# A change to a kernel

A Trainium2 kernel in Tile. Each change is traced through the code before it is run; then its result is given, and at the end why.

## The inputs

From the reference program:

~~~python
D_MODEL = 1024
BATCH = 1
SEQ = 1024
DEPTH = 2
DEC_BATCH = 1
DEC_SEQ = 64
PAST_LEN = 256
CHUNK = 64
HEAD_DIM = 64
A_HEADS = 4
A_BAND_CHUNKS = 8
A_REL_MAX = 128
A_REL_SIZE = (CHUNK - 1) + A_REL_MAX + 1
MLA_HEADS = 4
MLA_Q_RANK = 256
MLA_KV_RANK = 256
MLA_NOPE = 128
MLA_ROPE = 64
MLA_V = 128
SB_HEADS = 4
Q_BLOCK = 128
K_BLOCK = 128
Q_GROUPS = 8
BIG_POS = 2 ** 30
D_FF = 4 * D_MODEL
ROPE_THETA = 10000.0
EPS = 1e-6
NEG = -1e30
A_W = A_HEADS * HEAD_DIM
MLA_W = MLA_HEADS * MLA_V
SB_W = SB_HEADS * HEAD_DIM
MIX_W = A_W + MLA_W + SB_W
IN_COLS = 3 * A_W + MLA_Q_RANK + MLA_KV_RANK + MLA_ROPE + 3 * SB_W
kernel_name = "hybrid_chunkband_mla_stickbreak_stream_step"
_first_inputs = setup_inputs
_narrow_inputs = setup_inputs
~~~

The reference program's inputs, by name, type and shape:

~~~text
x_prompt: float32 [1, 1024, 1024]
x_sample: float32 [1, 64, 1024]
cache_a_k: float32 [2, 1, 256, 4, 64]
cache_a_v: float32 [2, 1, 256, 4, 64]
cache_mla_ckv: float32 [2, 1, 256, 256]
cache_mla_krope: float32 [2, 1, 256, 64]
cache_sb_k: float32 [2, 1, 256, 4, 64]
cache_sb_v: float32 [2, 1, 256, 4, 64]
g_mix: float32 [2, 1024]
w_in: float32 [2, 1024, 2112]
g_cq: float32 [2, 256]
g_ckv: float32 [2, 256]
w_uq: float32 [2, 256, 4, 192]
w_ukv: float32 [2, 256, 4, 256]
a_rel_bias: float32 [2, 4, 192]
g_out_a: float32 [2, 256]
g_out_mla: float32 [2, 512]
g_out_sb: float32 [2, 256]
w_out: float32 [2, 1024, 1024]
g_ffn: float32 [2, 1024]
w_up: float32 [2, 1024, 4096]
w_down: float32 [2, 4096, 1024]
g_final: float32 [1024]
~~~

## The kernel

This version passes the check below. Parts that the changes do not touch are left out, as marked.

~~~python
from contextlib import ExitStack
import numpy as np
import concourse.bass as bass
import concourse.tile as tile
from concourse import mybir
F32 = mybir.dt.float32
F32R = mybir.dt.float32r
BF16 = mybir.dt.bfloat16
AF = mybir.ActivationFunctionType
ALU = mybir.AluOpType
AX = mybir.AxisListType
PSUM = bass.MemoryType.PSUM
DRAM = bass.MemoryType.DRAM
DEPTH = 2
TP = 1024
TS = 64
T = TP + TS
# ... lines 18 to 20 left out
NKT = 11
CH = [(0, 384), (384, 384), (768, 320)]
KCH = [(0, 448), (448, 448), (896, 448)]
# ... lines 24 to 54 stand in the diff
class Kern:
    def __init__(self, tc, a):
        self.tc, self.nc, self.a = tc, tc.nc, a
    def pool(self, es, name, bufs=1, space=None, side="left"):
        kw = {} if space is None else dict(space=space)
        if space is not DRAM:
            kw["reuse_waits"] = "tile"
        if space is None:
            kw["side"] = side
        return es.enter_context(self.tc.tile_pool(name=name, bufs=bufs, **kw))
    def dma(self, out, in_):
        if in_.dtype == F32R:
            out, in_ = out.bitcast(F32), in_.bitcast(F32)
        return self.nc.sync.dma_start(out=out, in_=in_)
    def tt(self, out, a, b, op, eng=None):
# ... lines 70 to 104 stand in the diff
        ps = mm.tile([128, 512], F32, name="mm", tag="mm")[:, :n]
# ... lines 106 to 112 stand in the diff
            for k in range(8):
                hi, lo = at(H, 0, k, o, n), at(H, 1, k, o, n)
                g = self.gains[:, gcol + k:gcol + k + 1]
# ... lines 116 to 122 stand in the diff
            if rT is not None:
                ps = mm.tile([128, 512], F32, name="mm", tag="mm")[:, :6]
                nc.vector.memset(ps, 1.0)
                for i in range(3):
                    w = min(128, n - 128 * i)
                    for j in range(2):
                        nc.tensor.matmul(ps[:w, 2 * i:2 * i + 2], sh[:, j, 128 * i:128 * i + w], self.ones[:, 0:2],
                                         start=j == 0, stop=j == 1)
                self.rstd(rT[:, 6 * c:6 * c + 6], ps, 1024)
        return rs
    def norm_split(self, srcs, n, D, gcol, mm, hi, lo, done=None):
        nc = self.nc
        r = self.nt.tile([128, CW], F32, name="nr", tag="nr")[:, :n]
        self.rfeat(r, self.squares(srcs, n), D, mm)
        for k, x in enumerate(srcs):
            h = self.nt.tile([128, CW], F32, name="nh", tag="nsq", bufs=2)[:, :n]
            nc.vector.scalar_tensor_tensor(h, x, self.gains[:, gcol + k:gcol + k + 1], r, op0=ALU.mult, op1=ALU.mult)
            if hi:
                nc.scalar.copy(hi(k), h)
                self.lo(lo(k), h, hi(k))
            if done:
                done(k, h)
    def mm3(self, ps, whi, wlo, rhs, nk, n, first=True, last=True):
        nc = self.nc
        for k in range(nk):
            nc.tensor.matmul(ps, whi(k), rhs(0, k), start=first and k == 0, stop=False)
# ... lines 149 to 198 stand in the diff
        self.drain(l)
        self.queue.append((u, st))
    def drain(self, l):
        while self.queue:
            u, st = self.queue.pop(0)
            self.output(l, *u, *st)
    def values(self, l, grp):
# ... lines 206 to 211 stand in the diff
        nc, a = self.nc, self.a
        o, n = self.cols(i)
        ps = self.mm.tile([128, 512], F32, name="mm", tag="mm")
# ... lines 215 to 218 left out
        raw = self.vraw()
# ... lines 220 to 233 left out
        sp = self.stg.tile([128, 2 * CW], F32R, name="vsp", tag="split")[:, :512]
        sp = sp.rearrange("p (h l d) -> p h l d", h=4, l=2)
# ... lines 236 to 249 left out
    def krope(self, l):
        nc, a = self.nc, self.a
        hi, lo = self.weight(a["w_kr"][l], 8, 128)
        for (o, n), r in zip(CH, self.rmix):
            ps = self.proj(hi, lo, o, n)
            cs = self.stg.tile([128, CW], F32, name="cs", tag="raw")[:, :n]
            self.dma(cs, a["rope_k"][:, o:o + n])
            y = self.stg.tile([128, CW], F32, name="ky", tag="raw")[:, :n]
            self.tt(y, ps, r[:, :n], ALU.mult)
            self.tt(y, y, cs, ALU.mult, nc.gpsimd)
            nc.scalar.copy(cs[0:64], y[64:128])
            self.tt(y[0:64], y[0:64], cs[0:64], ALU.add)
            m = min(n, TP - o)
            self.dma(a["p_kr"][l, :, o:o + m], y[0:64, :m])
            if m < n:
                self.dma(a["s_kr"][l], y[0:64, m:n])
            sp = self.stg.tile([128, 2, CW], F32R, name="split", tag="split")[:, 0, :n]
            self.stack(sp, y)
# ... lines 268 to 273 stand in the diff
        self.stack(sp, raw)
        self.dma(self.scr["kr"][:, TP:TP + PAST], sp)
    def stack(self, sp, y):
        self.nc.scalar.copy(sp[0:64], y[0:64])
        self.lo(sp[64:128], y[0:64], sp[0:64])
    def Hx(self, j, k, o, n):
        return at(self.H, j, k, o, n)
    def proj(self, hi, lo, o, n):
        ps = self.mm.tile([128, 512], F32, name="mm", tag="mm")[:, :n]
        self.mm3(ps, lambda k: hi[:, k], lambda k: lo[:, k], lambda j, k: self.Hx(j, k, o, n), 8, n)
        return ps
    def ft_tile(self, l, name, t):
        nc, a = self.nc, self.a
        idx = {"qc": 0, "kc": 2, "cq": 4, "ckv": 6, "qa": 8, "ka": 10}[name] + t
        hi, lo = self.early.pop((l, name, t), None) or self.weight(a["w_ft"][l, idx], 8, 128)
        rows = slice(t * 128, t * 128 + 128)
        for (o, n), r in zip(CH, self.rmix):
            ps = self.proj(hi, lo, o, n)
            raw = self.stg.tile([128, CW], F32, name="raw", tag="raw")[:, :n]
            sp = self.stg.tile([128, 2, CW], F32R, name="split", tag="split")
            if name[0] == "q":
                sc = -0.125 if name == "qc" else 0.125
                nc.vector.scalar_tensor_tensor(raw, ps, sc, r[:, :n], op0=ALU.mult, op1=ALU.mult)
# ... lines 297 to 302 stand in the diff
            self.lo(sp[:, 1, :n], raw, sp[:, 0, :n], nc.gpsimd)
            dst = self.scr["k" + name[1]]
            m = min(n, TP - o)
# ... lines 306 to 312 left out
            if m < n:
                self.dma(dst[rows, :, TP + PAST:], sp[:, :, m:n])
                if name == "kc":
# ... lines 316 to 321 stand in the diff
            self.dma(raw, a["c_" + name][l, t])
            nc.scalar.copy(sp[:, 0], raw)
            self.lo(sp[:, 1], raw, sp[:, 0], nc.gpsimd)
            self.dma(self.scr["k" + name[1]][rows, :, TP:TP + PAST], sp)
            if name == "ka":
                self.dma(a["s_ak"][l, t, :, 0:192], raw[:, 64:PAST])
    def latent(self, l, name):
        nc, a = self.nc, self.a
        idx = {"cq": 4, "ckv": 6}[name]
        ws = [self.weight(a["w_ft"][l, idx + t], 8, 128) for t in range(2)]
        for (o, n), r in zip(CH, self.rmix):
            x = self.cp.tile([128, 2, CW], F32, name="lat", tag="P")
            for t in range(2):
                self.tt(x[:, t, :n], self.proj(*ws[t], o, n), r[:, :n], ALU.mult)
            m = min(n, TP - o)
            sp = [self.stg.tile([128, 2, CW], F32R, name="lsp", tag="split") for _ in range(2)]
            def done(k, h):
                dst = self.scr[name][:, k]
                if name == "cq":
                    self.dma(dst[:, :, o:o + n], sp[k][:, :, :n])
                    return
                self.dma(dst[:, :, o:o + m], sp[k][:, :, :m])
                self.dma(a["p_ckv"][l, k, :, o:o + m], h[:, :m])
                if m < n:
                    self.dma(dst[:, :, TP + PAST:], sp[k][:, :, m:n])
                    self.dma(a["s_ckv"][l, k], h[:, m:n])
# ... lines 348 to 353 stand in the diff
        self.qp = self.pool(es, "qp", 3, side="right")
        self.sp = self.pool(es, "sp", 2, side="right")
        self.cp = self.pool(es, "cp", 4, side="right")
# ... lines 357 to 365 stand in the diff
            return self.KV[kind, h]
        s = {"sb": "c", "a": "a"}[kind]
        K = self.kp.tile([128, KT], F32R, name="K", tag="K")
# ... lines 369 to 375 left out
    def load_q(self, name, h, t0, n, Q=None):
        if Q is None:
            Q = self.qp.tile([128, 2, 256], F32R, name="Q", tag="Q")
# ... lines 379 to 381 left out
    def scores(self, l, kind, h, g):
# ... lines 383 to 393 left out
        if kind == "mla":
            K, V = self.mla_kv[h]
            qq = self.sp.tile([128, 2, 2, 256], F32R, name="qq", tag="s")
            Q = self.load_q("qr", h, t0, tn, qq[:, 1])
            qn = qq[:, 0]
            self.dma(qn[:, :, :tn], self.scr["qn"][:, h, :, t0:t0 + tn])
        else:
            K, V = self.head_kv(kind, h)
            Q = self.load_q({"sb": "qc", "a": "qa"}[kind], h, t0, tn)
        P = []
# ... lines 404 to 412 stand in the diff
                sts += [(qn[:, 0, qo:qo + m], Kn[:, 0]), (qn[:, 0, qo:qo + m], Kn[:, 1]),
                        (qn[:, 1, qo:qo + m], Kn[:, 0])]
                K2 = Kr
            else:
                K2 = K
# ... lines 418 to 435 stand in the diff
        nc = self.nc
        items = {}
        for ti, (qo, m, blocks, i) in enumerate(tiles):
            for bi, (j, c, w) in enumerate(blocks):
# ... lines 440 to 449 left out
        packs.append(cur)
        O = self.mm.tile([128, 512], F32, name="O", tag="mm")
        total = sum(len(p) for p in packs)
        done = 0
# ... lines 454 to 460 stand in the diff
                    m = tiles[ti][1]
                    nc.tensor.transpose(tp[:w, cc:cc + m], P[ti][:, bi * 128:bi * 128 + w],
                                        self.cst[:m, C_ID:C_ID + m])
# ... lines 464 to 470 stand in the diff
                out = O[:, qo:qo + n]
                if kind == "mla":
# ... lines 473 to 493 left out
        acc = self.acc[kind == "mla"][r0:r1, t0:t0 + tn]
        if h == 0:
            nc.scalar.activation(acc, ob[r0:r1, :tn], AF.Square)
        else:
            sq = self.op.tile([128, 256], F32, name="osq", tag="oh")[r0:r1, :tn]
            nc.scalar.activation(sq, ob[r0:r1, :tn], AF.Square)
            self.tt(acc, acc, sq, ALU.add, nc.gpsimd)
# ... lines 501 to 525 stand in the diff
        return self.biases[l, h]
    def softmax(self, S, m, W, i, kind, l, h):
        nc = self.nc
        if kind == "a":
# ... lines 530 to 576 stand in the diff
        self.kr = self.p3.tile([128, KT], F32R, name="krs")
        self.dma(self.kr, self.scr["kr"])
        for o, n in ((0, 512), (512, 512), (TP + PAST, TS)):
            self.dma(ckv[:, :, :, o:o + n], self.scr["ckv"][:, :, :, o:o + n])
        raw = self.cp.tile([128, 2, 512], F32, name="cckv", tag="P")[:, :, :PAST]
        self.dma(raw, a["c_ckv"][l])
# ... lines 583 to 592 stand in the diff
            h = 2 * pr + hh
            kn = KN[:, hh]
            for o, n in KCH:
                ps = self.mm.tile([128, 512], F32, name="mm", tag="mm")[:, :n]
                self.mm3(ps, lambda k: uk[0][:, 2 * h + k], lambda k: uk[1][:, 2 * h + k],
# ... lines 598 to 603 stand in the diff
            n = 128 if j < 10 else 64
            o = 128 * j
            ps = self.mm.tile([128, 512], F32, name="mm", tag="mm")[:n, :256]
            for k in range(2):
                st = [ckv[:, k, s, o:o + n] for s in range(2)]
                nc.tensor.matmul(ps, st[0], uv[0][:, 2 * pr + k], start=k == 0, stop=False)
                nc.tensor.matmul(ps, st[0], uv[1][:, 2 * pr + k], start=False, stop=False)
# ... lines 611 to 616 stand in the diff
        self.mm = mm = self.pool(ex, "mm3", 8, PSUM)
        with ExitStack() as es:
            OH = self.hpool_tile("oh")
            opl = self.pool(es, "opl", 2, side="right")
            orp = self.pool(es, "orp", 2, side="right")
            for o, n in CH:
                self.dma(x[:, :, o:o + n], (self.scr["x"] if l else a["x"])[:, :, o:o + n])
                for gi, (k0, k1, accs) in enumerate(((6, 8, self.acc[0][0:64]), (0, 2, self.acc[0][64:128]),
                                                     (2, 6, self.acc[1]))):
                    p0, p1 = ((0, 64), (64, 128), (0, 128))[gi]
                    sh = self.nt.tile([128, 2, CW], F32R, name="nsh", tag="nsh")[p0:p1, :, :n]
# ... lines 628 to 631 left out
                    for k in range(k0, k1):
                        ob = opl.tile([128, CW], F32, name="ol", tag="ol", bufs=4)[:, :n]
                        self.dma(ob, self.scr["o"][:, k, o:o + n])
                        g = G_OUT + 8 * l + k
                        nc.vector.scalar_tensor_tensor(ob, ob, self.gains[:, g:g + 1], r, op0=ALU.mult, op1=ALU.mult)
                        nc.scalar.copy(at(OH, 0, k, o, n), ob)
                        self.lo(at(OH, 1, k, o, n), ob, at(OH, 0, k, o, n), nc.gpsimd)
            self.wx = self.pool(es, "wxo", 1, side="right")
            self.ft_pass(lambda d: a["w_out"][l, d], 8, x, lambda j, k, o, n: at(OH, j, k, o, n), mm)
    def phase3(self, l, last, ex):
# ... lines 642 to 671 stand in the diff
                    self.mm3(ps, lambda k: hi[:, k], lambda k: lo[:, k], lambda j, k: rhs(j, k, o, n), nk, n)
                    self.tt(x[:, d, o:o + n], ps, x[:, d, o:o + n], ALU.add)
# ... lines 674 to 681 left out
    def ffn_block(self, l, b, x, H, rs, up, tp, mm):
        nc, a = self.nc, self.a
        U = []
        for f in range(4):
            hi, lo = self.weight(a["w_up"][l, 4 * b + f], 8, 128)
            pss = [mm.tile([128, 512], F32, name="mm", tag="mm") for _ in CH]
# ... lines 688 to 693 left out
            for ps, r, (o, n) in zip(pss, rs, CH):
                t = tp.tile([128, CW], F32, name="t", tag="t")[:, :n]
                u2 = tp.tile([128, CW], F32, name="u2", tag="u2")[:, :n]
                nc.vector.scalar_tensor_tensor(t, ps[:, :n], 0.0, r[:, :n], op0=ALU.max, op1=ALU.mult)
                nc.scalar.activation(u[:, 0, o:o + n], t, AF.Square)
                self.tt(u2, t, t, ALU.mult, nc.gpsimd)
                self.lo(u[:, 1, o:o + n], u2, u[:, 0, o:o + n])
# ... lines 701 to 707 stand in the diff
            if len(d2s) == 1:
                for d, hi, lo in tiles:
                    pss = [mm.tile([128, 512], F32, name="mm", tag="mm") for _ in CH]
                    self.mm3w(pss, lambda k: hi[:, k], lambda k: lo[:, k], rhs, 4)
# ... lines 712 to 716 left out
                        ps = mm.tile([128, 512], F32, name="mm", tag="mm")[:, :n]
                        self.mm3(ps, lambda k: hi[:, k], lambda k: lo[:, k], lambda j, k: rhs(j, k, o, n), 4, n)
                        self.tt(x[:, d, o:o + n], ps, x[:, d, o:o + n], ALU.add)
    def build(self):
        nc, a, tc = self.nc, self.a, self.tc
        with ExitStack() as es:
            cp = self.pool(es, "const", 1)
# ... lines 724 to 731 stand in the diff
            self.cst = cp.tile([128, C_END], F32, name="cst")
            self.dma(self.cst, a["consts"])
            self.gains = cp.tile([128, G_END], F32, name="gains")
# ... lines 735 to 747 stand in the diff
            self.scr = {}
            for n, s, d in (("x", [128, 8, T], F32), ("o", [128, 8, T], F32),
                            ("qc", [256, 2, T], F32R), ("qa", [256, 2, T], F32R), ("qr", [256, 2, T], F32R),
                            ("kc", [256, 2, KT], F32R), ("ka", [256, 2, KT], F32R), ("kr", [128, KT], F32R),
                            ("qn", [128, 4, 2, T], F32R),
                            ("vsb", [128, 4, NKT, 128], F32R), ("va", [128, 4, NKT, 128], F32R),
                            ("cq", [128, 2, 2, T], F32R), ("ckv", [128, 2, 2, KT], F32R)):
                self.scr[n] = dp.tile(s, d, name="scr_" + n)
# ... lines 756 to 765 stand in the diff
                    self.acc = [accp.tile([128, T], F32, name=f"acc{i}") for i in range(2)]
                    self.phase1(l)
                    ex = ExitStack()
# ... lines 769 to 772 left out
    K, M = w.shape
# ... lines 774 to 777 left out
def layout(inp):
# ... lines 779 to 784 left out
    qa, ka, va, cq, ckv, kr, qc, kc, vc = (c(0, 256), c(256, 256), c(512, 256), c(768, 256), c(1024, 256),
                                           c(1280, 64), c(1344, 256), c(1600, 256), c(1856, 256))
    ft = np.concatenate([qc, kc, cq, ckv, qa, ka], 2)
    d["w_ft"] = np.stack([_tiles(ft[l], 8, 128) for l in range(DEPTH)])
# ... lines 789 to 793 left out
    side = lambda w, m: np.concatenate(list(_tiles(w, 2, m)), 1)
# ... lines 795 to 813 left out
    d["gains"] = np.concatenate(g, 1)
    t, s = np.arange(128)[:, None], np.arange(256)[None, :]
# ... lines 816 to 822 stand in the diff
    "p_kr": (DEPTH, 64, TP), "p_sbk": (DEPTH, 2, 128, TP), "p_sbv": (DEPTH, TP, 256),
    "s_ak": (DEPTH, 2, 128, PAST), "s_av": (DEPTH, PAST, 256), "s_ckv": (DEPTH, 2, 128, TS),
    "s_kr": (DEPTH, 64, TS), "s_sbk": (DEPTH, 2, 128, TS), "s_sbv": (DEPTH, TS, 256),
}
def unlayout(r):
    y = r["y"].transpose(1, 0, 2).reshape(1024, T).T
    ft = lambda z: np.swapaxes(z.reshape(DEPTH, 256, -1), 1, 2)
# ... lines 830 to 836 left out
def kernel(**inputs):
    import concourse.bacc as _bacc
    from concourse.bass_utils import run_bass_kernel_spmd as _run
    nc = _bacc.Bacc("TRN2", target_bir_lowering=False, num_devices=1)
    arrays = layout(inputs)
# ... lines 842 to 848 stand in the diff
~~~

## The check

Each version is built for the chip and then run in the instruction-level simulator with its race detector on. The run must end, and the outputs must be finite and agree with the reference within bounds. A version can fail by a data race, a semaphore race, a deadlock, NaN or inf, wrong values, a read of memory that it has not written, or a refusal by the build. The simulator fills memory that was never written with NaN and refuses most reads of bytes that still belong to an earlier tile. Tile gives a tile its slot at its first write; tiles of one tag take their slots in the order in which the code first writes them, while other ready work may be reordered; a deadlock over slots is found when the kernel is built.

## Change 1, to the kernel above

~~~diff
--- before.py
+++ after.py
@@ -24,31 +24,32 @@
 CW = 384
 WSLOT = 1024
 EPS = 1e-6
+N_SB = 16
 NEG = -1e30
 LN2 = 0.6931471805599453
 MLA_SCALE = 192 ** -0.5
 G_MIX, G_FFN, G_OUT, G_FIN, G_CQ, G_CKV, G_END = 0, 16, 32, 48, 56, 60, 64
-C_ID, C_U1, C_U2, C_NEG, C_SBB, C_SBM, C_END = 0, 128, 256, 384, 448, 576, 704
+C_ID, C_SBB, C_END = 0, 128, 256
+B_U1, B_U2, B_NEG, B_END = 0, 128, 256, 320
 def rope_tables():
     inv = (10000.0 ** (-np.arange(32) / 32)).astype(np.float32)
     pos = np.concatenate([np.arange(TP), PAST + np.arange(TS)]).astype(np.float32)
     ang = (pos[:, None] * inv[None]).astype(np.float32).astype(np.float64)
     return np.cos(ang).astype(np.float32), np.sin(ang).astype(np.float32)
 def constants():
-    c = np.zeros((128, C_END), np.float32)
+    c, b = np.zeros((128, C_END), np.float32), np.zeros((128, B_END), np.float32)
     i = np.arange(128)
     c[:, C_ID:C_ID + 128] = np.eye(128)
-    c[0, C_U1:C_U1 + 64] = 1
-    c[0, C_U2 + 64:C_U2 + 128] = 1
-    c[0, C_NEG:C_NEG + 64] = NEG
+    b[0, B_U1:B_U1 + 64] = 1
+    b[0, B_U2 + 64:B_U2 + 128] = 1
+    b[0, B_NEG:B_NEG + 64] = NEG
     causal = i[None, :] < i[:, None]
-    c[:, C_SBB:C_SBB + 128] = np.where(causal, NEG, 40.0)
-    c[:, C_SBM:C_SBM + 128] = np.where(causal, 1.0, 0.0)
+    c[:, C_SBB:C_SBB + 128] = np.where(causal, NEG, 200.0)
     cos, sin = rope_tables()
     cf = np.concatenate([cos.T] * 4, 0)
     sf = np.concatenate([-sin.T, sin.T] * 2, 0)
     kf = np.concatenate([cf[:64], sf[:64]], 0)
-    return c, np.ascontiguousarray(np.stack([cf, sf], 1)), kf
+    return c, b, np.ascontiguousarray(np.stack([cf, sf], 1)), kf
 def at(H, j, k, o, n):
     c = min(o // CW, 2)
     return H[c][:, j, k, o - c * CW:o - c * CW + n]
@@ -70,35 +71,43 @@
         (eng or self.nc.vector).tensor_tensor(out, a, b, op=op)
     def lo(self, out, x, hi, eng=None):
         self.tt(out, x, hi.bitcast(F32), ALU.subtract, eng)
-    def weight(self, src, kt, m, lo_eng=None, pool=None):
-        raw = self.wraw.tile([128, WSLOT], F32, name="wraw", tag="wraw")[:, :kt * m]
+    def weight(self, src, kt, m, pool=None):
+        w = (pool or self.wp).tile([128, 2, WSLOT], F32R, name="w", tag="w")[:, :, :kt * m]
+        w = w.rearrange("p j (k m) -> p j k m", k=kt)
+        raw = self.wr.tile([128, WSLOT], F32, name="wraw", tag="wraw")[:, :kt * m]
         raw = raw.rearrange("p (k m) -> p k m", k=kt)
         self.dma(raw, src)
-        w = (pool or self.wp).tile([128, 2, WSLOT], F32R, name="w", tag="w")[:, :, :kt * m]
-        w = w.rearrange("p j (k m) -> p j k m", k=kt)
         self.nc.scalar.copy(w[:, 0], raw)
-        self.lo(w[:, 1], raw, w[:, 0], lo_eng)
+        self.lo(w[:, 1], raw, w[:, 0], self.weng)
         return w[:, 0], w[:, 1]
     def rstd(self, out, ss, D, p=128):
         nc = self.nc
-        m = self.nt.tile([128, CW], F32, name="nm", tag="nm")[:p, :ss.shape[-1]]
+        m = self.nt.tile([128, CW], F32, name="nm", tag="nsq", bufs=2)[:p, :ss.shape[-1]]
         nc.scalar.activation(out, ss, AF.Ln, scale=2.0 ** -40 / D, bias=self.cb[:p, 0:1])
         nc.scalar.activation(out, out, AF.Exp, scale=-0.5, bias=self.cb[:p, 1:2])
         nc.scalar.activation(m, ss, AF.Identity, scale=-0.5 / D, bias=self.cb[:p, 2:3])
         self.tt(m, m, out, ALU.mult)
         self.tt(m, m, out, ALU.mult)
         nc.vector.scalar_tensor_tensor(out, m, 1.5, out, op0=ALU.add, op1=ALU.mult)
-    def squares(self, srcs, n, add_eng=None):
-        nc = self.nc
-        acc = self.nt.tile([128, CW], F32, name="nacc", tag="nacc")[:, :n]
+    def squares(self, srcs, n, np=None):
+        nc = self.nc
+        pool, bufs = (np, 3) if np else (self.nt, 2)
+        new = lambda tag, bufs: pool.tile([128, CW], F32, name=tag, tag=tag, bufs=bufs)[:, :n]
+        accs, engs = {}, {}
         for k, x in enumerate(srcs):
-            sq = self.nt.tile([128, CW], F32, name="nsq", tag="nsq", bufs=2)[:, :n] if k else acc
-            nc.scalar.activation(sq, x, AF.Square)
-            if k:
-                self.tt(acc, acc, sq, ALU.add, add_eng)
-        sh = self.nt.tile([128, 2, CW], F32R, name="nsh", tag="nsh")[:, :, :n]
-        nc.vector.tensor_copy(sh[:, 0], acc)
-        self.lo(sh[:, 1], acc, sh[:, 0])
+            e = int(np is not None and k % 3 == 2)
+            if e not in accs:
+                accs[e] = new(f"nacc{e}", 2 if np else 1)
+                nc.scalar.activation(accs[e], x, AF.Square)
+            else:
+                sq = new("nsq", bufs)
+                nc.scalar.activation(sq, x, AF.Square)
+                self.tt(accs[e], accs[e], sq, ALU.add, nc.gpsimd if e else None)
+        if 1 in accs:
+            self.tt(accs[0], accs[0], accs[1], ALU.add)
+        sh = pool.tile([128, 2, CW], F32R, name="nsh", tag="nsh", bufs=2 if np else 1)[:, :, :n]
+        nc.vector.tensor_copy(sh[:, 0], accs[0])
+        self.lo(sh[:, 1], accs[0], sh[:, 0])
         return sh
     def rfeat(self, out, sh, D, mm, ones=None):
         n = sh.shape[-1]
@@ -106,7 +115,7 @@
         for j in range(2):
             self.nc.tensor.matmul(ps, self.ones if ones is None else ones, sh[:, j], start=j == 0, stop=j == 1)
         self.rstd(out, ps, D)
-    def prep(self, x, gcol, H, mm, rT=None):
+    def prep(self, x, gcol, H, mm, np, rT=None):
         nc = self.nc
         rs = []
         for c, (o, n) in enumerate(CH):
@@ -116,7 +125,7 @@
                 nc.scalar.activation(hi, x[:, k, o:o + n], AF.Copy, scale=g)
                 nc.vector.scalar_tensor_tensor(lo, x[:, k, o:o + n], g, hi.bitcast(F32),
                                                op0=ALU.mult, op1=ALU.subtract)
-            sh = self.squares([x[:, k, o:o + n] for k in range(8)], n, nc.gpsimd)
+            sh = self.squares([x[:, k, o:o + n] for k in range(8)], n, np)
             r = self.rp.tile([128, CW], F32, name="r", tag="r")
             self.rfeat(r[:, :n], sh, 1024, mm)
             rs.append(r)
@@ -149,50 +158,49 @@
             nc.tensor.matmul(ps, whi(k), rhs(1, k), start=False, stop=False)
             nc.tensor.matmul(ps, wlo(k), rhs(0, k), start=False, stop=last and k == nk - 1)
     def phase1(self, l):
-        a = self.a
+        nc, a = self.nc, self.a
         with ExitStack() as e0:
             self.open_attn(e0)
             self.queue = []
-            self.p2 = self.pool(e0, "p2", 1, side="right")
+            self.weng = nc.gpsimd
             with ExitStack() as e1:
                 self.stg = self.pool(e1, "stg", 2, side="right")
-                self.ft_tile(l, "kc", 0)
-                self.values(l, "sb")
+                for g in (self.ft_tile(l, "kc", 0), self.values(l, "sb"), self.ft_tile(l, "qc", 0)):
+                    list(g)
                 self.cached_values(l)
-                self.ft_tile(l, "qc", 0)
-                fill = [(1, lambda: self.ft_tile(l, "kc", 1)), (1, lambda: self.ft_tile(l, "qc", 1)),
-                        (2, lambda: self.latent(l, "cq")), (2, lambda: self.latent(l, "ckv")),
-                        (1, lambda: self.krope(l)),
-                        (1, lambda: self.ft_tile(l, "ka", 0)), (1, lambda: self.ft_tile(l, "qa", 0)),
-                        (2, lambda: self.values(l, "a")),
-                        (1, lambda: self.ft_tile(l, "ka", 1)), (1, lambda: self.ft_tile(l, "qa", 1))]
+                ft = lambda name, t: (3, self.ft_tile(l, name, t))
+                one = [ft("kc", 1), ft("qc", 1), (3, self.krope(l)), ft("ka", 0), ft("qa", 0), (6, self.values(l, "a")),
+                       ft("ka", 1), ft("qa", 1)]
+                two = [(6, self.latent(l, "cq")), (6, self.latent(l, "ckv"))]
+                two += [(1, self.mla_queries(l, g)) for g in range(5)]
                 units = [("sb", h, g) for h in range(4) for g in (4, 0, 1, 2, 3)]
-                self.mix(l, units[:16], fill)
+                self.mix(l, units[:N_SB], one, two)
             self.p3 = self.pool(e0, "p3", 1, side="right")
-            self.mix(l, units[16:], [(2, lambda: self.mla_queries(l)), (2, lambda: self.mla_load(l)),
-                                     (2, lambda: self.mla_pair(l, 0))])
-            for pr in range(2):
-                if pr:
-                    self.mla_pair(l, 1)
-                units = []
-                for g in (4, 0, 1, 2, 3):
-                    for h in (2 * pr, 2 * pr + 1):
-                        units += [("mla", h, g)] + ([("a", h, g)] if pr == 0 else [])
-                    if pr == 0:
-                        units += []
-                if pr == 0:
-                    units += [("a", h, g) for h in (2, 3) for g in (4, 0, 1, 2, 3)]
-                self.mix(l, units, [])
+            band = [("a", h, g) for h in range(4) for g in (4, 0, 1, 2, 3)]
+            self.mix(l, units[N_SB:] + band[:5], [(1, self.mla_load(l)), (4, self.mla_pair(l, 0))])
+            mla = [("mla", h, g) for g in (4, 0, 1, 2, 3) for h in (0, 1)]
+            self.mix(l, [u for p in zip(mla, band[5:15]) for u in p])
+            self.mix(l, band[15:], [(4, self.mla_pair(l, 1))])
+            self.mix(l, [("mla", h, g) for g in (0, 1, 2, 4, 3) for h in (2, 3)])
             self.drain(l)
-    def mix(self, l, units, fill):
-        tot, done, c = sum(w for w, _ in fill), 0, 0
-        for w, f in fill:
-            f()
-            c += w
-            while done < len(units) * c / tot:
-                self.push(l, units[done])
-                done += 1
-        for u in units[done:]:
+        self.weng = nc.vector
+    def mix(self, l, units, *streams):
+        tot = [sum(w for w, _ in st) for st in streams]
+        gens = [(c for _, g in st for c in g) for st in streams]
+        done = [0.0] * len(streams)
+        pushed = 0
+        live = set(range(len(streams)))
+        while live:
+            i = min(live, key=lambda i: done[i] / tot[i])
+            c = next(gens[i], None)
+            if c is None:
+                live.remove(i)
+                continue
+            done[i] += c
+            while pushed < len(units) * min(1, sum(done) / sum(tot)):
+                self.push(l, units[pushed])
+                pushed += 1
+        for u in units[pushed:]:
             self.push(l, u)
     def push(self, l, u):
         st = self.scores(l, *u)
@@ -206,6 +214,7 @@
         ws = [self.weight(self.a["w_v" + grp][l, :, 4 * i:4 * i + 4], 4, 256) for i in range(2)]
         for i in range(NT):
             self.value_tile(l, grp, i, lambda j, k: ws[k // 4][j][:, k % 4])
+            yield 0.67
     def cols(self, t):
         return (t * 128, 128) if t < 8 else (TP, TS)
     def value_tile(self, l, grp, i, w):
@@ -268,6 +277,7 @@
             self.dma(self.scr["kr"][:, o:o + m], sp[:, :m])
             if m < n:
                 self.dma(self.scr["kr"][:, TP + PAST:], sp[:, m:n])
+            yield 1
         raw = self.stg.tile([128, CW], F32, name="raw", tag="raw")[:, :PAST]
         sp = self.stg.tile([128, 2, CW], F32R, name="split", tag="split")[:, 0, :PAST]
         self.dma(raw[0:64], a["c_kr"][l])
@@ -297,6 +307,7 @@
                 nc.scalar.copy(sp[:, 0, :n], raw)
                 self.lo(sp[:, 1, :n], raw, sp[:, 0, :n], nc.gpsimd)
                 self.dma(self.scr["q" + name[1]][rows, :, o:o + n], sp[:, :, :n])
+                yield 1
                 continue
             self.tt(raw, ps, r[:, :n], ALU.mult)
             nc.scalar.copy(sp[:, 0, :n], raw)
@@ -316,6 +327,7 @@
                     self.dma(a["s_sbk"][l, t], raw[:, m:n])
                 else:
                     self.dma(a["s_ak"][l, t, :, 192:256], raw[:, m:n])
+            yield 1
         if name[0] == "k":
             raw = self.stg.tile([128, CW], F32, name="raw", tag="raw")[:, :PAST]
             sp = self.stg.tile([128, 2, CW], F32R, name="split", tag="split")[:, :, :PAST]
@@ -348,6 +360,7 @@
             gcol = (G_CQ if name == "cq" else G_CKV) + 2 * l
             self.norm_split([x[:, k, :n] for k in range(2)], n, 256, gcol, self.mm,
                             lambda k: sp[k][:, 0, :n], lambda k: sp[k][:, 1, :n], done)
+            yield 2
     def open_attn(self, es):
         self.kp = self.pool(es, "kp", 2, side="right")
         self.vp = self.pool(es, "vp", 2, side="right")
@@ -357,9 +370,8 @@
         self.pt = self.pool(es, "pt", 4, side="right")
         self.sm = self.pool(es, "sm", 4, side="right")
         self.op = self.pool(es, "op", 1, side="right")
-        self.ps_s = self.pool(es, "ps_s", 2, PSUM)
-        self.ps_t = self.pool(es, "ps_t", 2, PSUM)
-        self.mm = self.pool(es, "mm", 2, PSUM)
+        self.ps_s = self.pool(es, "ps_s", 5, PSUM)
+        self.mm = self.pool(es, "mm", 3, PSUM)
         self.KV = {}
     def head_kv(self, kind, h):
         if (kind, h) in self.KV:
@@ -404,9 +416,9 @@
         for qo, m, blocks, i in tiles:
             W = sum(b[2] for b in blocks)
             c0 = blocks[0][1]
-            S = self.ps_s.tile([128, 1024], F32, name="S", tag="S")
-            off = 0 if W <= 512 else 512 - W // 2
-            pieces = [(off, c0, W)] if W <= 512 else [(off, c0, W // 2), (512, c0 + W // 2, W // 2)]
+            np = 1 if W <= 512 else 2
+            pw = W // np
+            S = [self.ps_s.tile([128, 512], F32, name="S", tag="S") for _ in range(np)]
             sts = []
             if kind == "mla":
                 Kn, Kr = K
@@ -418,18 +430,18 @@
             sts += [(Q[:, j, qo:qo + m], K2) for j in range(2)]
             masks = []
             if kind != "sb" and i < 8:
-                masks.append((C_U1, off + W - 64))
+                masks.append((B_U1, S[-1][:, pw - 64:pw]))
                 if kind == "a" and i >= 4:
-                    masks.append((C_U2, off))
+                    masks.append((B_U2, S[0][:, 0:64]))
             for si, (st, mv) in enumerate(sts):
                 last = si == len(sts) - 1
                 if last:
                     for u, mo in masks:
-                        nc.tensor.matmul(S[:, mo:mo + 64], self.cbf[:, u - C_U1:u - C_U1 + 128],
-                                         self.cbf[:, C_NEG - C_U1:C_NEG - C_U1 + 64], start=False, stop=False)
-                for po, kc, pw in pieces:
-                    nc.tensor.matmul(S[:m, po:po + pw], st, mv[:, kc:kc + pw], start=si == 0, stop=last)
-            S = S[:m, off:off + W]
+                        nc.tensor.matmul(mo, self.cbf[:, u:u + 128],
+                                         self.cbf[:, B_NEG:B_NEG + 64], start=False, stop=False)
+                for p in range(np):
+                    nc.tensor.matmul(S[p][:m, :pw], st, mv[:, c0 + p * pw:c0 + p * pw + pw], start=si == 0, stop=last)
+            S = [s[:m, :pw] for s in S]
             P.append(self.stick(S, m, W, i) if kind == "sb" else self.softmax(S, m, W, i, kind, l, h))
         return tiles, P, V, t0, tn
     def output(self, l, kind, h, g, tiles, P, V, t0, tn):
@@ -454,7 +466,7 @@
         for pack in packs:
             kw = pack[0][0][1]
             width = sum(x[2] for x in pack)
-            tp = self.ps_t.tile([128, 512], F32, name="Tp", tag="Tp")
+            tp = self.ps_s.tile([128, 512], F32, name="Tp", tag="S")
             for (j, w), c, n in pack:
                 cc = c
                 for ti, bi in items[j, w]:
@@ -464,7 +476,8 @@
                     cc += m
             pt = self.pt.tile([128, 2, 512], F32R, name="PT", tag="PT")
             nc.scalar.copy(pt[:kw, 0, :width], tp[:kw, :width])
-            self.lo(pt[:kw, 1, :width], tp[:kw, :width], pt[:kw, 0, :width])
+            nc.vector.scalar_tensor_tensor(pt[:kw, 1, :width], tp[:kw, :width], 1.0, pt[:kw, 0, :width].bitcast(F32),
+                                           op0=ALU.min, op1=ALU.subtract)
             for (j, w), c, n in pack:
                 qo = tiles[items[j, w][0][0]][0]
                 first, last = done == 0, done == total - 1
@@ -501,25 +514,29 @@
     def stick(self, S, m, W, i):
         nc = self.nc
         dw = 128 if i < 8 else 64
-        d0 = W - dw
-        self.tt(S[:, d0:W], S[:, d0:W], self.cst[:m, C_SBB:C_SBB + dw], ALU.max)
+        pw = W // len(S)
+        Sd = S[-1][:, pw - dw:pw]
+        self.tt(Sd, Sd, self.cst[:m, C_SBB:C_SBB + dw], ALU.max)
         e = self.cp.tile([128, 1024], F32, name="e", tag="P")[:m, :W]
         s = self.sp.tile([128, 1024], F32, name="s", tag="s")[:m, :W]
         G = e
-        nc.scalar.activation(e, S, AF.Abs)
+        for p, Sp in enumerate(S):
+            nc.scalar.activation(e[:, p * pw:p * pw + pw], Sp, AF.Abs)
         nc.scalar.activation(e, e, AF.Exp, scale=-1.0)
         nc.scalar.activation(e, e, AF.Ln, bias=1.0)
-        nc.vector.scalar_tensor_tensor(s, S, 0.0, e, op0=ALU.max, op1=ALU.add)
-        nc.gpsimd.tensor_scalar(G[:, W - 1:W], s[:, W - 1:W], -1.0, 0.0, op0=ALU.mult, op1=ALU.add)
-        nc.vector.tensor_tensor_scan(G[:, 0:W - 1][:, ::-1], S[:, 1:W][:, ::-1], s[:, 0:W - 1][:, ::-1],
-                                     G[:, W - 1:W], op0=ALU.add, op1=ALU.subtract)
+        for p, Sp in enumerate(S):
+            c = slice(p * pw, p * pw + pw)
+            nc.vector.scalar_tensor_tensor(s[:, c], Sp, 0.0, e[:, c], op0=ALU.max, op1=ALU.add)
+        nc.vector.tensor_scalar(G[:, W - 1:W], s[:, W - 1:W], -1.0, None, op0=ALU.mult)
+        for p in reversed(range(len(S))):
+            c0, c1, z = max(p * pw - 1, 0), p * pw + pw - 1, int(p == 0)
+            nc.vector.tensor_tensor_scan(G[:, c0:c1][:, ::-1], S[p][:, z:pw][:, ::-1], s[:, c0:c1][:, ::-1],
+                                         G[:, c1:c1 + 1], op0=ALU.add, op1=ALU.subtract)
         nc.scalar.activation(G, G, AF.Exp)
-        nc.gpsimd.tensor_scalar(G, G, 1.0, 1.0, op0=ALU.min, op1=ALU.mult)
-        self.tt(G[:, d0:W], G[:, d0:W], self.cst[:m, C_SBM:C_SBM + dw], ALU.mult, nc.gpsimd)
         return G
     def band_bias(self, l, h):
         if self.biases.get((l, h)) is None:
-            b = self.p2.tile([128, 256], F32, name="bias", tag="bias", bufs=2)
+            b = self.p3.tile([128, 256], F32, name="bias", tag="bias", bufs=2)
             self.dma(b, self.a["rel"][l, :, h])
             self.nc.vector.tensor_scalar(b, b, self.relc[:, 4 * l + h:4 * l + h + 1], None, op0=ALU.subtract)
             self.biases[l, h] = b
@@ -530,47 +547,57 @@
             dw = 128 if i < 8 else 64
             b = min(W, 128 + dw)
             bias = self.band_bias(l, h)
-            self.tt(S[:, W - b:W], S[:, W - b:W], bias[:m, 128 + dw - b:128 + dw], ALU.add)
-        mx = self.sm.tile([128, 4], F32, name="mx", tag="mx")
-        nc.vector.tensor_reduce(mx[:m, 1:2], S, op=ALU.max, axis=AX.X, negate=True)
+            Sb = S[-1][:, W // len(S) - b:]
+            self.tt(Sb, Sb, bias[:m, 128 + dw - b:128 + dw], ALU.add)
+        mx = self.sm.tile([128, 6], F32, name="mx", tag="mx")[:m]
         P = self.cp.tile([128, 1024], F32, name="P", tag="P")[:m, :W]
-        nc.scalar.activation(P, S, AF.Exp, bias=mx[:m, 1:2], accum_out=mx[:m, 2:3])
-        nc.vector.reciprocal(mx[:m, 3:4], mx[:m, 2:3])
-        nc.gpsimd.tensor_scalar(P, P, mx[:m, 3:4], 0.0, op0=ALU.mult, op1=ALU.add)
+        pw = W // len(S)
+        for p, Sp in enumerate(S):
+            nc.vector.tensor_reduce(mx[:, p:p + 1], Sp, op=ALU.max, axis=AX.X, negate=True)
+        if len(S) == 2:
+            self.tt(mx[:, 0:1], mx[:, 0:1], mx[:, 1:2], ALU.min)
+        for p, Sp in enumerate(S):
+            nc.scalar.activation(P[:, p * pw:p * pw + pw], Sp, AF.Exp, bias=mx[:, 0:1], accum_out=mx[:, 2 + p:3 + p])
+        if len(S) == 2:
+            self.tt(mx[:, 2:3], mx[:, 2:3], mx[:, 3:4], ALU.add)
+        nc.vector.reciprocal(mx[:, 4:5], mx[:, 2:3])
+        nc.gpsimd.tensor_scalar(P, P, mx[:, 4:5], 0.0, op0=ALU.mult, op1=ALU.add)
         return P
-    def mla_queries(self, l):
+    def mla_queries(self, l, g):
         nc, a = self.nc, self.a
-        wr = self.weight(a["w_uqr"][l], 4, 128)
-        wn = self.weight(a["w_uqn"][l], 8, 128)
-        for o in range(0, T, 256):
-            n = min(256, T - o)
-            cq = self.cp.tile([128, 2, 2, 256], F32R, name="cqc", tag="P")[:, :, :, :n]
-            self.dma(cq, self.scr["cq"][:, :, :, o:o + n])
-            cs = self.sp.tile([128, 2, 512], F32, name="cs", tag="s")[:, :, :n]
-            self.dma(cs, a["rope_q"][:, :, o:o + n])
-            def proj(w, i):
-                ps = self.mm.tile([128, 512], F32, name="mm", tag="mm")[:, :n]
-                self.mm3(ps, lambda k: w[0][:, 2 * i + k], lambda k: w[1][:, 2 * i + k], lambda j, k: cq[:, k, j], 2, n)
-                return ps
-            for pr in range(2):
-                ps = proj(wr, pr)
-                y = self.cp.tile([128, 2, 512], F32, name="y", tag="P")[:, :, :n]
-                nc.scalar.activation(y[:, 0], ps, AF.Copy, scale=MLA_SCALE)
-                for b in range(4):
-                    self.dma(y[32 * b:32 * b + 32, 1], y[32 * (b ^ 1):32 * (b ^ 1) + 32, 0])
-                self.tt(y, y, cs, ALU.mult, nc.gpsimd)
-                self.tt(y[:, 0], y[:, 0], y[:, 1], ALU.add, nc.gpsimd)
-                sp = self.qp.tile([128, 2, 256], F32R, name="rsp", tag="Q")[:, :, :n]
-                nc.scalar.copy(sp[:, 0], y[:, 0])
-                self.lo(sp[:, 1], y[:, 0], sp[:, 0])
-                self.dma(self.scr["qr"][128 * pr:128 * pr + 128, :, o:o + n], sp)
-            for h in range(4):
-                ps = proj(wn, h)
-                sp = self.qp.tile([128, 2, 256], F32R, name="nsp", tag="Q")[:, :, :n]
-                nc.scalar.activation(sp[:, 0], ps, AF.Copy, scale=MLA_SCALE)
-                nc.vector.scalar_tensor_tensor(sp[:, 1], ps, MLA_SCALE, sp[:, 0].bitcast(F32),
+        if g == 0:
+            self.wq = self.weight(a["w_uqr"][l], 4, 128), self.weight(a["w_uqn"][l], 8, 128)
+        o, n = (256 * g, 256) if g < 4 else (TP, TS)
+        cq = self.cp.tile([128, 2, 2, 256], F32R, name="cqc", tag="P")[:, :, :, :n]
+        self.dma(cq, self.scr["cq"][:, :, :, o:o + n])
+        cy = self.cp.tile([128, 4, 256], F32, name="cy", tag="P")[:, :, :n]
+        cs, y = cy[:, 0:2], cy[:, 2:4]
+        self.dma(cs, a["rope_q"][:, :, o:o + n])
+        def proj(w, i):
+            ps = self.mm.tile([128, 512], F32, name="mm", tag="mm")[:, :n]
+            self.mm3(ps, lambda k: w[0][:, 2 * i + k], lambda k: w[1][:, 2 * i + k], lambda j, k: cq[:, k, j], 2, n)
+            return ps
+        sp = self.sp.tile([128, 2, 2, 256], F32R, name="qsp", tag="s")[:, :, :, :n]
+        for pr in range(2):
+            ps = proj(self.wq[0], pr)
+            nc.vector.scalar_tensor_tensor(y[:, 0], ps, MLA_SCALE, cs[:, 0], op0=ALU.mult, op1=ALU.mult)
+            for b in range(4):
+                p, q = 32 * b, 32 * (b ^ 1)
+                nc.scalar.activation(y[p:p + 32, 1], ps[q:q + 32], AF.Copy, scale=MLA_SCALE)
+            self.tt(y[:, 1], y[:, 1], cs[:, 1], ALU.mult, nc.gpsimd)
+            self.tt(y[:, 0], y[:, 0], y[:, 1], ALU.add, nc.gpsimd)
+            nc.scalar.copy(sp[:, pr, 0], y[:, 0])
+            self.lo(sp[:, pr, 1], y[:, 0], sp[:, pr, 0])
+            self.dma(self.scr["qr"][128 * pr:128 * pr + 128, :, o:o + n], sp[:, pr])
+        for h2 in range(2):
+            sp = self.sp.tile([128, 2, 2, 256], F32R, name="qsp", tag="s")[:, :, :, :n]
+            for e in range(2):
+                ps = proj(self.wq[1], 2 * h2 + e)
+                nc.scalar.activation(sp[:, e, 0], ps, AF.Copy, scale=MLA_SCALE)
+                nc.vector.scalar_tensor_tensor(sp[:, e, 1], ps, MLA_SCALE, sp[:, e, 0].bitcast(F32),
                                                op0=ALU.mult, op1=ALU.subtract)
-                self.dma(self.scr["qn"][:, h, :, o:o + n], sp)
+            self.dma(self.scr["qn"][:, 2 * h2:2 * h2 + 2, :, o:o + n], sp)
+        yield 1
     def mla_load(self, l):
         nc, a = self.nc, self.a
         self.ckv = ckv = self.lp.tile([128, 2, 2, KT], F32R, name="ckvn", tag="H")
@@ -583,10 +610,10 @@
         nc.scalar.copy(ckv[:, :, 0, TP:TP + PAST], raw)
         self.lo(ckv[:, :, 1, TP:TP + PAST], raw, ckv[:, :, 0, TP:TP + PAST])
         self.mla_kv = {}
-        self.uk = self.weight(a["w_uk"][l], 8, 128)
-        self.uv = self.weight(a["w_uv"][l], 4, 256)
+        yield 1
     def mla_pair(self, l, pr):
-        nc, ckv, uk, uv = self.nc, self.ckv, self.uk, self.uv
+        nc, ckv = self.nc, self.ckv
+        uk, uv = self.weight(self.a["w_uk"][l], 8, 128), self.weight(self.a["w_uv"][l], 4, 256)
         KN = self.lp.tile([128, 2, 2, KT], F32R, name="kn", tag="H")
         V = self.lp.tile([128, 2, NKT, 256], F32R, name="vm", tag="H")
         for hh in range(2):
@@ -598,6 +625,7 @@
                          lambda j, k: ckv[:, k, j, o:o + n], 2, n)
                 nc.scalar.copy(kn[:, 0, o:o + n], ps)
                 self.lo(kn[:, 1, o:o + n], ps, kn[:, 0, o:o + n])
+                yield 0.33
             c = 128 * hh
             self.mla_kv[h] = (kn, self.kr), (lambda s, j, w, V=V, c=c: V[:w, s, j, c:c + 128])
         for j in range(NKT):
@@ -611,6 +639,7 @@
                 nc.tensor.matmul(ps, st[1], uv[0][:, 2 * pr + k], start=False, stop=k == 1)
             nc.scalar.copy(V[:n, 0, j], ps)
             self.lo(V[:n, 1, j], ps, V[:n, 0, j])
+            yield 0.18
     def merge(self, l, ex):
         nc, a = self.nc, self.a
         self.x = x = self.pool(ex, "xp", 1).tile([128, 8, T], F32, name="x")
@@ -642,30 +671,45 @@
         nc, a, x, mm = self.nc, self.a, self.x, self.mm
         with ExitStack() as es:
             H2 = self.hpool_tile("h2")
-            rs = self.prep(x, G_FFN + 8 * l, H2, mm)
+            with ExitStack() as e2:
+                rs = self.prep(x, G_FFN + 8 * l, H2, mm, self.pool(e2, "np", 1, side="right"))
             with ExitStack() as e2:
                 up = self.pool(e2, "up", 4, side="right")
                 self.wx = self.pool(e2, "wx", 1, side="right")
                 tp = self.pool(e2, "tp", 1, side="right")
                 for b in range(8):
                     self.ffn_block(l, b, x, H2, rs, up, tp, mm)
+            np = self.pool(es, "np", 1, side="right")
             if last:
                 for o, n in CH:
-                    self.norm_split([x[:, k, o:o + n] for k in range(8)], n, 1024, G_FIN, mm, None, None,
-                                    lambda k, h: self.dma(a["y"][:, k, o:o + n], h))
+                    self.final(x, o, n, mm, np)
             else:
                 for o, n in CH:
                     self.dma(self.scr["x"][:, :, o:o + n], x[:, :, o:o + n])
-                self.norm_mix(l + 1, x, mm)
+                self.norm_mix(l + 1, x, mm, np)
+    def final(self, x, o, n, mm, np):
+        nc = self.nc
+        r = self.rp.tile([128, CW], F32, name="r", tag="r")[:, :n]
+        self.rfeat(r, self.squares([x[:, k, o:o + n] for k in range(8)], n, np), 1024, mm)
+        y = np.tile([128, 8, CW], F32, name="y", tag="y", bufs=2)[:, :, :n]
+        for k in range(8):
+            g = self.gains[:, G_FIN + k:G_FIN + k + 1]
+            if k % 3 == 2:
+                nc.scalar.activation(y[:, k], x[:, k, o:o + n], AF.Copy, scale=g)
+                self.tt(y[:, k], y[:, k], r, ALU.mult, nc.gpsimd)
+            else:
+                nc.vector.scalar_tensor_tensor(y[:, k], x[:, k, o:o + n], g, r, op0=ALU.mult, op1=ALU.mult)
+            if k % 2:
+                self.dma(self.a["y"][:, k - 1:k + 1, o:o + n], y[:, k - 1:k + 1])
     def hpool_tile(self, name):
         return [self.lp.tile([128, 2, 8, CW], F32R, name=name, tag="H") for _ in CH]
-    def norm_mix(self, l, x, mm):
+    def norm_mix(self, l, x, mm, np):
         self.H = self.hpool_tile("h")
         self.rT = self.rp.tile([128, 18], F32, name="rT", tag="rT", bufs=2)
-        self.rmix = self.prep(x, G_MIX + 8 * l, self.H, mm, self.rT)
+        self.rmix = self.prep(x, G_MIX + 8 * l, self.H, mm, np, self.rT)
     def ft_pass(self, src, nk, x, rhs, mm):
         for ds in ([0, 1, 2], [3], [4], [5, 6, 7]):
-            ws = [self.weight(src(d), 8, 128, None, self.wx if len(ds) > 1 and d == ds[1] else None) for d in ds]
+            ws = [self.weight(src(d), 8, 128, self.wx if len(ds) > 1 and d == ds[1] else None) for d in ds]
             for o, n in CH:
                 for d, (hi, lo) in zip(ds, ws):
                     ps = mm.tile([128, 512], F32, name="mm", tag="mm")[:, :n]
@@ -701,7 +745,7 @@
             U.append(u)
         rhs = lambda j, k, o, n: U[k][:, j, o:o + n]
         for d2s in ([0], [1], [2], [3]) if b < 7 else ([0], [1, 2, 3]):
-            ws = [self.weight(a["w_dn"][l, b, d2], 8, 128, None, self.wx if b == 7 and d2 == 2 else None)
+            ws = [self.weight(a["w_dn"][l, b, d2], 8, 128, self.wx if b == 7 and d2 == 2 else None)
                   for d2 in d2s]
             tiles = [(2 * d2 + e, w[0][:, 4 * e:4 * e + 4], w[1][:, 4 * e:4 * e + 4])
                      for d2, w in zip(d2s, ws) for e in range(2)]
@@ -724,8 +768,9 @@
             dp = self.pool(es, "scratch", 1, DRAM)
             self.nt = self.pool(es, "nt", 1)
             self.rp = self.pool(es, "rp", 3)
-            self.wraw = self.pool(es, "wraw", 2)
-            self.wp = self.pool(es, "wp", 2)
+            self.wp = self.pool(es, "wp", 3)
+            self.wr = self.pool(es, "wr", 2)
+            self.weng = nc.vector
             self.early, self.biases = {}, {}
             self.lp = self.pool(es, "H", 3)
             nc.scalar.preload_act_table_set("natural_log_exp_and_others")
@@ -735,13 +780,15 @@
             self.dma(self.gains, a["gains"])
             self.relc = cp.tile([128, 8], F32, name="relc")
             self.dma(self.relc, a["relc"])
-            self.cbf = cp.tile([128, C_SBB - C_U1], BF16, name="cbf")
-            nc.vector.tensor_copy(self.cbf, self.cst[:, C_U1:C_SBB])
+            self.cbf = cp.tile([128, B_END], BF16, name="cbf")
+            units = self.nt.tile([128, CW], F32, name="units", tag="nsq", bufs=2)[:, :B_END]
+            self.dma(units, a["units"])
+            nc.vector.tensor_copy(self.cbf, units)
             self.cb = cp.tile([128, 4], F32, name="cb")
             nc.vector.memset(self.cb[:, 0:1], EPS * 2.0 ** -40)
             nc.vector.memset(self.cb[:, 1:2], -20.0 * LN2)
             nc.vector.memset(self.cb[:, 2:3], -0.5 * EPS)
-            one = cp.tile([128, 128], F32, name="one")
+            one = self.nt.tile([128, CW], F32, name="one", tag="nsq", bufs=2)[:, :128]
             nc.vector.memset(one, 1.0)
             self.ones = cp.tile([128, 128], F32R, name="ones")
             nc.vector.tensor_copy(self.ones, one)
@@ -756,10 +803,11 @@
             self.early[0, "kc", 0] = self.weight(a["w_ft"][0, 2], 8, 128)
             with ExitStack() as e0:
                 x = self.pool(e0, "x0", 1, side="right").tile([128, 8, T], F32, name="x")
+                np = self.pool(e0, "np", 1, side="right")
                 mm = self.pool(e0, "mm0", 4, PSUM)
                 for o, n in CH:
                     self.dma(x[:, :, o:o + n], a["x"][:, :, o:o + n])
-                self.norm_mix(0, x, mm)
+                self.norm_mix(0, x, mm, np)
             for l in range(DEPTH):
                 with ExitStack() as ea:
                     accp = self.pool(ea, "accp", 1, side="right")
@@ -816,7 +864,7 @@
     idx = np.clip(128 + t - s, -63, 128) + 63
     d["rel"] = f["a_rel_bias"][:, :, idx].transpose(0, 2, 1, 3)
     d["relc"] = np.broadcast_to(f["a_rel_bias"][:, :, 191].reshape(1, 8), (128, 8))
-    d["consts"], d["rope_q"], d["rope_k"] = constants()
+    d["consts"], d["units"], d["rope_q"], d["rope_k"] = constants()
     return {k: np.ascontiguousarray(v) for k, v in d.items()}
 OUTS = {
     "y": (128, 8, T), "p_ak": (DEPTH, 2, 128, 512), "p_av": (DEPTH, 512, 256), "p_ckv": (DEPTH, 2, 128, TP),
@@ -842,7 +890,7 @@
     aps = {n: nc.dram_tensor("in_" + n, v.shape, mybir.dt.from_np(v.dtype), kind="ExternalInput").ap()
            for n, v in arrays.items()}
     aps.update({n: nc.dram_tensor("out_" + n, s, F32, kind="ExternalOutput").ap() for n, s in OUTS.items()})
-    with tile.TileContext(nc) as tc:
+    with tile.TileContext(nc, schedule_with_timeline_sim=True) as tc:
         Kern(tc, aps).build()
     r = _run(nc, [{"in_" + n: v for n, v in arrays.items()}], core_ids=[0])
     return unlayout({n: r.results[0]["out_" + n] for n in OUTS})
~~~

### Trace

1. Hunks in diff order.
   - Constants: `C_SBM` goes, the fill 40.0 becomes 200.0, and the unit rows move to a new input `units`.
   - `weight`: `w` comes from `wp` (3 slots) and raw from `wr` (2); the low half runs on `self.weng`.
   - `squares`, `prep`: optional pool `np`, two accumulators, tags `nacc0`, `nacc1`, `nsq`, `nsh`.
   - `phase1`, `mix`: fill work becomes generators, in two interleaved streams.
   - `values`, `krope`, `ft_tile`, `latent`: yields.
   - `open_attn`: `ps_s` 5 banks, `mm` 3, `ps_t` gone.
   - `scores`, `output`: `S` is one or two one-bank tiles; `Tp` shares tag `S`; the clip moves into the low half.
   - `stick`, `softmax`: per-piece work; the bias moves to `p3`.
   - `mla_queries`, `mla_load`, `mla_pair`: generators; `self.wq` holds two weights over five yields.
   - `phase3`, `final`, `norm_mix`: pool `np`.
   - `build`, `layout`: `units`, `one` in tag `nsq`, scheduler option.

2. Constants. `cbf` has `B_END` = 320 columns, filled from `units`, itself loaded by `self.dma(units, a["units"])`. `d["units"]` is supplied by `constants()`. The masks use columns 0, 128 and 256, inside 320. `a["units"]` is named from `arrays`, so the name exists. Closed.

3. Banks. `self.pool(es, "ps_s", 5, PSUM)` plus `"mm", 3` is 8 one-bank tiles. The Trainium skill's PSUM page gives 8 banks of 2 KiB per partition, and each `[128, 512]` F32 tile is exactly one. Closed.

4. Score pieces. For W = 640, `np` = 2 and `pw` = 320: columns c0..c0+319 and c0+320..c0+639. Each piece is its own one-bank tile with its own `start=si == 0`, so neither clears the other's bits. The masks go to the last 64 columns of `S[-1]` and the first 64 of `S[0]`. The bias needs b = 256, at most 320. For W = 1024 a piece is 512. Closed.

5. `stick`. Does the scan join across pieces? W = 1024, p = 1: c0 = 511, c1 = 1023, z = 0, so G[511:1023] uses S[1][0:512] and starts from G[1023]. p = 0: c0 = 0, c1 = 511, z = 1, so G[0:511] uses S[0][1:512] and starts from G[511], which p = 1 wrote. Lengths match: 512, then 511. Is the removed multiplicative mask needed? A masked key has S = 200 and s = 200, so G runs -200, then -200 + 200 - 200 = -200, and exp(-200) is below fp32 range. The first visible key gets -200 + 200 - s = -s. Closed. One tensor input of the scan is in PSUM and one in SBUF, which is legal.

6. `softmax`. Negated maxima in columns 0 and 1, combined by `ALU.min`; sums in 2 and 3; reciprocal in 4. Column 3 is read only if `len(S) == 2`, after p = 1 wrote it. Closed. In `output`, hi plus (min(tp, 1) - hi) gives min(tp, 1), which replaces the removed clip.

7. `mix`, the stream clock. `one` totals 3+3+3+3+3+6+3+3 = 27; `two` totals 6+6+5 = 17. The stream with the smaller `done[i] / tot[i]` advances.
   - Start: one 1 (.037), two 2 (.118), one up to 4 (.148), two 4 (.235), one up to 7 (.259), two 6 (.353), one up to 10 (.370).
   - Latent `ckv` begins: two 8 (.471), one up to 13 (.481), two 10 (.588).
   - One 14, 15 (.556): `qa` 0 ends and `values(l, "a")` begins; tiles 0 and 1 take it to 16.34 (.605). Two 12 (.706) with `ckv`'s third chunk.
   - One 17.01, 17.68, 18.35, 19.02 (.7044), still under .7059, then 19.69 (.729): tiles 2 to 6.
   - Two at .7059 is now smaller: `mla_queries(l, 0)` runs, to 13 (.765).
   - One at .729 is then smaller: value tiles 7 and 8 follow, to 21.03.
   `sb` heads 2 and 3 start at unit 10, reached after `kc` 1 and `qc` 1 (one = 6), so data order holds.

8. Weight slots at the first overlap. `ckv` holds two of the three `w` slots while `values` takes `ws = [... for i in range(2)]`. Values' first weight takes the slot from `qa` 0; its second waits on `ckv`'s third chunk, which comes after value tiles 0 and 1 in code order. Can that get free? If tiles 0 and 1 write their `mm` tile first with the first weight, they hold two of three `mm` slots, and `ckv`'s projections can use the third. The loop in `value_tile` is among the lines left out, so this spot is not claimed either way.

9. Weight slots at the second overlap. When query group 0 starts, `ckv` is finished. Both `ws` of `values` are live, because tiles 7 and 8 are still to come, and `ws[k // 4]` uses both. That leaves one slot. `self.wq = self.weight(a["w_uqr"][l], 4, 128), self.weight(a["w_uqn"][l], 8, 128)` asks for two. `w_uqr` takes the free slot. The first write of `w_uqn`, `self.nc.scalar.copy(w[:, 0], raw)`, must wait for a release. `w_uqr` is not released early either, since groups 1 to 4 read it. So only a `values` weight can free the slot, after tile 8.

10. Can tiles 7 and 8 go ahead by reordering? Tile 7 begins with `ps = self.mm.tile([128, 512], F32, name="mm", tag="mm")`. Group 0 comes earlier in code and contains `ps = proj(self.wq[1], 2 * h2 + e)`, also tag `mm`, whose first matmul in `mm3` reads `whi(0)`, that is `w_uqn`. Tiles of one tag are first written in code order, so tile 7's `ps` cannot be written before that projection's `ps`. Free banks in `mm` do not help. The cycle is: `w_uqn` copy → release of a `values` weight → tiles 7 and 8 → first write of the `wn` projection's `mm` tile → `w_uqn` copy. It is closed.

11. Check of the count: could a fourth slot exist? `self.wp = self.pool(es, "wp", 3)`, and neither call passes `pool`, so `pool or self.wp` gives three. `NT` is left out, but `cols` has eight 128-row tiles plus the 64-row one, and nine yields of 0.67 match the weight of 6. The cycle stands.

12. Remaining places. `lp` tag `H` has 3 slots: `ckvn`, `kn`, `vm`, then the second pair needs two. The last `mla` unit of heads 0 and 1 is drained by the push of `band[14]`, before `mla_pair(l, 1)` writes. Bias slots (2) serve heads in order 0 to 3. `y` in `final` is written for k-1 and k before each two-column DMA. The SBUF total cannot be formed from the printed lines.

13. Weighing. The arithmetic of `stick`, `softmax` and the score pieces closes. The interleaving asks for four live weights out of three slots, and the order of tag `mm` shuts off the only way out on every schedule. The forecast is a deadlock over slots, found when the kernel is built; the spot in step 8 could only bring the same result sooner.

Verdict before the run: it deadlocks (chance of passing: 8 in 100).

### Result

The version deadlocked.

~~~text
DeadlockException: Deadlock detected!
Tile K_4234 (needed by I-4236, InstDMACopy from kernel.py::69) is waiting for a slot of tag 'K' (without tag= or offset=, a tile's tag is its name) of pool 'kp' (bufs=2); all of that tag's slots are held by K_2658, K_3722.
Tile ckvn_3914 (needed by I-3917, InstDMACopy from kernel.py::69) is waiting for a slot of tag 'H' of pool 'H' (bufs=3); all of that tag's slots are held by h_125, h_126, h_127.
Tile wraw_3656 (needed by I-3657, InstDMACopy from kernel.py::69) is waiting for a slot of tag 'wraw' (without tag= or offset=, a tile's tag is its name) of pool 'wr' (bufs=2); all of that tag's slots are held by wraw_2955, wraw_3231.
Tile w_2954 (needed by I-2957, InstTensorCopy from kernel.py::80) is waiting for a slot of tag 'w' (without tag= or offset=, a tile's tag is its name) of pool 'wp' (bufs=3); all of that tag's slots are held by w_2496, w_2501, w_2949.
Tile Q_3924 (needed by I-3925, InstDMACopy from kernel.py::69) is waiting for a slot of tag 'Q' (without tag= or offset=, a tile's tag is its name) of pool 'qp' (bufs=3); all of that tag's slots are held by Q_3266, Q_3484, Q_3728.
Tile S_3289 (needed by I-3291, InstMatmult from kernel.py::443) is waiting for a slot of tag 'S' (without tag= or offset=, a tile's tag is its name) of pool 'ps_s' (bufs=5); all of that tag's slots are held by S_3073, S_3086, S_3269, S_3270, S_3288.
Tile cy_3153 (needed by I-3154, InstDMACopy from kernel.py::69) is waiting for a slot of tag 'P' of pool 'cp' (bufs=4); all of that tag's slots are held by cqc_2959, cqc_3151, e_3077, e_3090.
If the tiles on a line above must be live at the same time, raise bufs= for their tag or give some of them another tag.
  line 893, in kernel: with tile.TileContext(nc, schedule_with_timeline_sim=True) as tc:
~~~

## Trying a fix

Steps 9 to 11 found this. The waiting `w_2954` is `w_uqn`; `w_2949` is `w_uqr`, and `w_2496`, `w_2501` are the `ws` pair of `values(l, "a")`. All two-weight generators belong in one stream, which also mends step 8's overlap with `ckv` and needs no fourth slot.

~~~diff
--- before.py
+++ after.py
@@ -170,7 +170,7 @@
                 self.cached_values(l)
                 ft = lambda name, t: (3, self.ft_tile(l, name, t))
-                one = [ft("kc", 1), ft("qc", 1), (3, self.krope(l)), ft("ka", 0), ft("qa", 0), (6, self.values(l, "a")),
+                one = [ft("kc", 1), ft("qc", 1), (3, self.krope(l)), ft("ka", 0), ft("qa", 0),
                        ft("ka", 1), ft("qa", 1)]
-                two = [(6, self.latent(l, "cq")), (6, self.latent(l, "ckv"))]
+                two = [(6, self.latent(l, "cq")), (6, self.latent(l, "ckv")), (6, self.values(l, "a"))]
                 two += [(1, self.mla_queries(l, g)) for g in range(5)]
                 units = [("sb", h, g) for h in range(4) for g in (4, 0, 1, 2, 3)]
~~~

Stream `one` now keeps one weight live and `two` at most two, so three `wp` slots suffice wherever the streams interleave. The totals become 21 and 23, and `kc` 1 and `qc` 1 still end before unit 10; `cq` still precedes the queries. No space is added. The remaining risk is a fault the deadlock hid: the SBUF total, or a later slot or value fault in code not reached before. Chance of passing: 80 in 100.

The patched version passed the check.

The pass confirms that keeping the two-weight generators in one stream removes the deadlock, and that no second fault lay behind it in the check; the patched version was not run on a chip. It cures the fault. It gives up the overlap of `values(l, "a")` with the latents and the queries, while both streams remain. A fourth `wp` slot is another place to mend, but only with room made elsewhere for its 8 KiB a partition.

## Why change 1 failed

The check's rule decides it: tiles of one tag are first written in code order, so a tile cannot be written past an earlier one of its tag that still waits, even with banks free. Where no other slot of the tag can come free, a request is safe only if the last use of the held slot does not depend on that request, by data or by a tag's code order. Before the change `wp` had two slots, but `f()` ran each fill whole, and `mla_queries` came after `values` had ended, so weights of these two fills never had to be live together.

On a chip. The build stops while the instructions are being ordered, so no program exists and nothing reaches a chip.

The trace in hindsight. Steps 7, 9 and 10 decide it and hold: the clock recounts to 19.69 of 27 against 12 of 17. Step 10's `mm` ordering is not printed in the message, but nothing there contradicts it. Step 8 rested on the left-out loop of `value_tile`; both `ws` holding slots shows that this spot was passed in the failing build. Step 11 rested on the left-out `NT`, supported by `cols` and the yield weight. `h_125` to `h_127` still held fits the unfinished `ka` 1 and `qa` 1, which read all three. Step 12 left the SBUF total open; the patched version passed with the same pools, so it fits.

To carry over. When sequential fills become interleaved generators, run the interleaving by hand and count the tiles of each tag held across yields against `bufs`. Then check whether the work that would free a slot sits behind another tag's code order.
